# A change to a kernel

A Trainium2 kernel in Tile. Each change is traced through the code before it is run; then its result is given, and at the end why.

## The inputs

From the reference program:

~~~python
D_MODEL = 2048
BATCH = 1
SEQ = 512
DEPTH = 1
CTX_LEN = 256
GRID_W = 64
D_MIX = D_MODEL
D_GDN = D_MIX // 2
D_RWKV = D_MIX - D_GDN
GDN_HEAD = 128
GDN_HEADS = D_GDN // GDN_HEAD
RWKV_HEAD = 64
RWKV_HEADS = D_RWKV // RWKV_HEAD
CONV_K = 5
CHUNK = 64
LORA_W = 96
LORA_A = 96
EPS = 1e-6
GN_EPS = 64e-5
GDN_COLS = 4 * D_GDN + 4 * GDN_HEADS
RWKV_SHIFT_COLS = 3 * D_RWKV + 2 * LORA_W + 2 * LORA_A
RWKV_COLS = RWKV_SHIFT_COLS + D_RWKV
IN_COLS = GDN_COLS + RWKV_COLS
_first_inputs = first_inputs
_narrow_inputs = first_inputs
D_MIX_2 = D_MODEL
HEAD_DIM = 64
D_ATTN = D_MIX_2 // 2
D_CONV = D_MIX_2 - D_ATTN
N_Q_HEADS = D_ATTN // HEAD_DIM
N_KV_HEADS = 4
GQA_GROUP = N_Q_HEADS // N_KV_HEADS
D_KV = N_KV_HEADS * HEAD_DIM
WINDOW = 128
BLOCK = 128
CONV_WIDTH = 31
CONV_GROUPS = D_CONV // HEAD_DIM
N_BUCKETS = 32
MAX_DISTANCE = 128
LN_EPS = 1e-5
ALPHA = (2.0 * DEPTH) ** 0.25
BETA = (8.0 * DEPTH) ** -0.25
D_IN = sum(SPLIT_SIZES)
_first_inputs_2 = second_inputs
def setup_inputs(seed=0):
    out = dict(first_inputs(seed))
    for name, value in second_inputs(seed + 1).items():
        if name != "x":
            out[name + "_2"] = value
    return out
def setup_inputs(seed=0):
    import zlib
    import numpy as np
    out = dict(_drawn_inputs(seed))
    spreads = {}
    factors = {'sinks_2': 2.88, 'conv_b_2': 8.0}
    for name, (base, spread) in spreads.items():
        noise = np.random.default_rng([zlib.crc32(name.encode()), seed]).standard_normal(out[name].shape)
        drawn = base * np.exp(spread * noise) if base else spread * noise
        out[name] = jnp.asarray(drawn.astype(out[name].dtype))
    for name, factor in factors.items():
        out[name] = (out[name] * factor).astype(out[name].dtype)
    return out
~~~

## The kernel

This version passes the check below. Parts that the changes do not touch are left out, as marked.

~~~python
import functools
import math
from contextlib import ExitStack
import numpy as np
import concourse.bass as bass
import concourse.tile as tile
from concourse import mybir
FT = mybir.dt.float32
FR = mybir.dt.float32r
AF = mybir.ActivationFunctionType
OP = mybir.AluOpType
AX = mybir.AxisListType
PSUM = bass.MemoryType.PSUM
DRAM = bass.MemoryType.DRAM
P = 128
D = 2048
KT = 16
NX = 512
NCTX = 256
NTOK = NX + NCTX
EPS = 1e-6
NH = 8
KA = 13
def _pack(cols):
    off, pos, parts = {}, 0, []
    for name, a in cols:
        off[name] = pos
        pos += a.shape[1]
        parts.append(a)
    return np.ascontiguousarray(np.concatenate(parts, axis=1).astype(np.float32)), off
def _vec(a):
    return np.asarray(a).reshape(-1, P).T
def _pad(a, n):
    a = np.asarray(a)
    return np.concatenate([a, np.zeros((n - a.shape[0],) + a.shape[1:], a.dtype)], axis=0)
def _wtiles(w, k=D):
    kt = k // P
    n = w.shape[1] // P
    return np.ascontiguousarray(w.reshape(kt, P, n, P).transpose(2, 1, 0, 3))
VOFF = {}
def _rwkv_mask(d):
    s = np.arange(64)
    a = s[:, None] < s[None, :]
    r = (s[:, None] + s[None, :] <= 63) if d else (s[:, None] <= s[None, :])
    return np.tile(np.concatenate([a, r], axis=1), (2, 1)).astype(np.float32)
# ... lines 46 to 58 left out
class Acc:
    def __init__(self, tc):
        self.tc, self.first, self.after = tc, {}, None
    def __call__(self, out, lhsT, rhs, sync=False):
        half = out.start_partition() if callable(out.start_partition) else out.start_partition
        first = self.first.get(half)
        i = self.tc.nc.tensor.matmul(out, lhsT, rhs, start=first is None, stop=True, skip_group_check=True)
        if first is None:
            self.first[half] = i
        else:
            self.tc.add_manual_dep(i.ins, (self.after or first).ins.name, mybir.DependencyInfo(
                mybir.DependencyClass.Sync if sync else mybir.DependencyClass.NoSync, mybir.DependencyReason.DATA), reason="accumulates behind the first")
        return i
# ... lines 72 to 136 left out
    r0 = 4128
# ... lines 138 to 146 left out
        for c0 in (r0, r0 + 1024, r0 + 2048, r0 + 3456):
# ... lines 148 to 167 left out
def _mark(nc, label):
    pass
def build(tc, a, dbg=None):
    nc = tc.nc
    mark = lambda l: _mark(nc, l)
    tile_pool = functools.partial(tc.tile_pool, reuse_waits="tile")
    PE, V, S, G, SY = nc.tensor, nc.vector, nc.scalar, nc.gpsimd, nc.sync
    root = ExitStack()
    with root:
        cst = root.enter_context(tile_pool(name="cst", bufs=1))
        dram = root.enter_context(tile_pool(name="scr", bufs=1, space=DRAM))
        CO = VOFF["consts"]
        consts = cst.tile([P, a["consts"].shape[1]], FT, name="consts")
        vecs = {}
        def load_vecs(nm, pool, eng):
            vecs[nm] = pool.tile([P, a[nm].shape[1]], FT, name=nm)
            eng.dma_start(vecs[nm], a[nm])
        def cc(name, n=1):
            return consts[:, CO[name]:CO[name] + n]
        def vc(name, i=0, n=1):
            nm = next(v for v in vecs if name in VOFF[v])
            return vecs[nm][:, VOFF[nm][name] + i:VOFF[nm][name] + i + n]
        ident = cc("ident", P)
        ones = cc("ones").to_broadcast([P, P])
        y_scr = dram.tile([KT, P, NX], FT, name="y_scr")
        mh = cst.tile([P, 1], FT, name="mh")
        V.memset(mh, -0.5)
        def rsqrt_pow(out, in_, n):
            G.tensor_tensor(out, in_, mh[:in_.shape[0]].to_broadcast([in_.shape[0], n]), op=OP.pow)
        cacts = cst.tile([P, 2, KT], FT, name="cacts")
        ada = cst.tile([P, 3, KT], FT, name="ada")
        wpool = root.enter_context(tile_pool(name="w", bufs=3))
        cctx = ExitStack()
        hxp = cctx.enter_context(tile_pool(name="hx", bufs=1))
        actx = ExitStack()
        hctx = ExitStack()
        hcp = hctx.enter_context(tile_pool(name="hc", bufs=1, side="right"))
        hxh = [hxp.tile([P, NX], FR, name=f"hxh{k}") for k in range(KT)]
        hch = [hcp.tile([P, NCTX], FR, name=f"hch{k}") for k in range(KT)]
        hxl, hcl = [None] * KT, [None] * KT
        mm = [actx.enter_context(tile_pool(name="mps", bufs=2, space=PSUM))]
        def split_w(src):
            shape = list(src.shape)
            raw = wpool.tile(shape, FT, name="w_f", bufs=4)
            SY.dma_start(raw, src)
            wh = wpool.tile(shape, FR, name="w_h", bufs=2)
            wl = wpool.tile(shape, FR, name="w_l", bufs=2)
            S.activation(wh, raw, AF.Copy)
            G.tensor_tensor(wl, raw, wh, op=OP.subtract)
            return wh, wl
        lps = ExitStack()
        lp = lps.enter_context(tile_pool(name="lps", bufs=1, space=PSUM))
        with ExitStack() as ph:
            sb = ph.enter_context(tile_pool(name="n_sb", bufs=1))
# ... lines 222 to 224 left out
            th = sb.tile([P, 32], FT, name="c_th")
            cact = sb.tile([P, KT, 2], FT, name="cact")
# ... lines 227 to 234 left out
            crow = sb.tile([P, 2, D], FT, name="crow")
            junk = sb.tile([P, D], mybir.dt.bfloat16, name="n_junk")
            sjunk = sb.tile([P, D], mybir.dt.bfloat16, name="s_junk")
            for i in range(2):
                for g in range(4):
                    pc = mm[0].tile([P, 4, P], FT, name="pc", tag="mm")
# ... lines 241 to 243 left out
            xT = [hxp.tile([P, NX], FT, name=f"xT{k}", tag=f"hxl{k}") for k in range(KT)]
            cT = [hcp.tile([P, NCTX], FT, name=f"cT{k}", tag=f"hcl{k}") for k in range(KT)]
            def rows_t(t):
                xt = sb.tile([P, D], FT, name="xt", tag="big", bufs=7)
                SY.dma_start(xt, a["x"][(t - 2) * P:(t - 1) * P] if t >= 2 else a["ctx"][t * P:(t + 1) * P])
                ss = sb.tile([P, 1], FT, name="n_ss", bufs=2)
# ... lines 250 to 253 left out
                for g in range(4):
                    pt = mm[0].tile([P, 4, P], FT, name="px", tag="mm")
# ... lines 256 to 260 left out
            mod = sb.tile([P, 2, KT, 2], FT, name="mod")
            bg = sb.tile([P, KT], FT, name="bg")
            V.tensor_scalar(bg, vc("b_ada", KT, KT), 1.0, None, op0=OP.add)
            lx = [lp.tile([P, NX], FT, name=f"lx{i}") for i in range(4)]
            lc = [lp.tile([P, 2, NCTX], FT, name=f"lc{i}") for i in range(2)]
            lca = [Acc(tc), Acc(tc)]
            def dots(t, out):
                wt = sb.tile([P, D], FT, name="wt", tag="big", bufs=7)
                SY.dma_start(wt, a["w_ada_t"][t])
                for i in range(2):
                    V.scalar_tensor_tensor(junk, wt, 1.0, crow[:, i, :], op0=OP.mult, op1=OP.mult, accum_out=out[:, i:i + 1])
            def mod_dots(kt):
                dots(kt, mod[:, 1, kt])
                V.tensor_scalar(mod[:, 1, kt, :], mod[:, 1, kt, :], bg[:, kt:kt + 1], vc("norm_g", kt), op0=OP.add, op1=OP.mult)
                if kt % 4 == 3:
                    dots(KT + kt // 4, mod[:, 0, kt])
                    V.tensor_scalar(mod[:, 0, kt, :], mod[:, 0, kt, :], vc("b_ada", kt), None, op0=OP.add)
            def shift_cols(b):
                pa = mm[0].tile([2, NX], FT, name="pa", tag="mm")
                for q in range(4):
                    wk = sb.tile([P, 4, 384], FT, name="wk", tag="big", bufs=7, padded_shape=[P, 4, 512])
# ... lines 282 to 288 left out
                ar = sb.tile([2, NX], FT, name="ar")
                V.tensor_copy(ar[:, :384], pa[:, :384])
                pt = mm[0].tile([P, 3, 2], FT, name="pt", tag="mm")
# ... lines 292 to 294 left out
            for kt in range(KT):
# ... lines 296 to 300 left out
                for i, (src, hi, lo, pool, n) in enumerate(((xT, hxh, hxl, hxp, NX), (cT, hch, hcl, hcp, NCTX))):
                    hf = sb.tile([P, n], FT, name=f"hf{i}", bufs=2)
# ... lines 303 to 305 left out
                    lo[kt] = pool.tile([P, n], FR, name=f"h{nm}l{kt}", tag=f"h{nm}l{kt}")
# ... lines 307 to 311 left out
        lora_scr = dram.tile([2, 2, 96, NTOK], FT, name="lora_scr")
        def in_proj(wt, x=True, ctx=True, pace=ExitStack):
            px = mm[0].tile([P, NX], FT, name="mm") if x else None
            pc = mm[0].tile([P, NX], FT, name="mm") if ctx else None
# ... lines 316 to 325 left out
            return px, pc
        def shift_ranges(first, half_at):
            if not half_at:
                return [(0, P, first)]
            r = [(0, half_at, 0)]
            s0 = half_at
            while s0 < P:
                step = 32 if s0 % 64 else 64
                r.append((s0, s0 + step, 1))
                s0 += step
            return r
# ... lines 337 to 356 left out
        omu = cst.tile([P, 28], FT, name="omu")
# ... lines 358 to 360 left out
        gk = gsb.enter_context(tile_pool(name="gk", bufs=1))
        consts_a = gk.tile([P, a["consts_a"].shape[1]], FT, name="consts_a")
        S.dma_start(consts_a, a["consts_a"])
        load_vecs("vecs_a", gk, S)
        ga = gsb.enter_context(tile_pool(name="ga", bufs=1))
        gtmp = ExitStack()
        gp = gtmp.enter_context(tile_pool(name="g0", bufs=1))
        gates = gp.tile([P, 6, 32], FT, name="gates")
        for i in range(4):
            px, pc = lx[i], lc[i // 2][:, i % 2]
            m = vc("mu", 24 + i)
            dst = ga.tile([96, NTOK], FT, name="lo", tag="t3", bufs=4)
# ... lines 373 to 377 left out
            if i == 0:
                graw = ga.tile([P, NTOK], FT, name="graw", tag="t3", bufs=4)
# ... lines 380 to 382 left out
        gps = gsb.enter_context(tile_pool(name="gps", bufs=2, space=PSUM))
        pg = gps.tile([P, 6, 32], FT, name="pg", tag="g")
# ... lines 385 to 388 left out
        def gt(name, pool=None):
            return (pool or gp).tile([P, 6, 2, 8], FT, name=name)
# ... lines 391 to 394 left out
        V.tensor_tensor(su, su, sx, op=OP.min)
        S.activation(su, su, AF.Exp)
        V.tensor_scalar(sv, su, 2.0, None, op0=OP.add)
        V.reciprocal(sv, sv)
        V.tensor_tensor(su, su, sv, op=OP.mult)
        V.tensor_tensor(sv, su, su, op=OP.mult)
# ... lines 401 to 403 left out
        V.scalar_tensor_tensor(sw, sw, 1.0, su, op0=OP.add, op1=OP.mult)
        V.tensor_scalar(sw, sw, 2.0, None, op0=OP.mult)
        V.scalar_tensor_tensor(sx, sx, 0.0, sw, op0=OP.max, op1=OP.add)
        alog = gp.tile([P, 16], FT, name="alog")
# ... lines 408 to 413 left out
        V.tensor_scalar(beta, beta, 0.5, 0.5, op0=OP.mult, op1=OP.add)
        NR = 6
        rst = gp.tile([8, NTOK], FT, name="rst")
# ... lines 417 to 420 left out
        for d in range(2):
            rows = gp.tile([8, NR, NTOK], FT, name=f"rows{d}")
            for g0 in range(0, 6, 4):
                n = min(4, 6 - g0)
                pr = gps.tile([8, 4, P], FT, name="pr", tag="g")
# ... lines 426 to 432 left out
            tot = gp.tile([8, 12, 4], FT, name="tot")
# ... lines 434 to 443 left out
            E = r4[:, 3]
# ... lines 445 to 454 left out
            for r in range(NR):
                pr = gps.tile([P, 6, 8], FT, name="prt", tag="g")
# ... lines 457 to 464 left out
        gp = gsb.enter_context(tile_pool(name="g1", bufs=1))
        bstate = gsb.enter_context(tile_pool(name="g2", bufs=1))
        cps = gsb.enter_context(tile_pool(name="cps", bufs=2, space=PSUM))
        DG = bstate.tile([P, 32, 32], FT, name="DG")
        G.memset(DG, 0.0)
        PW = NTOK + 6
        def gdn_head(h):
            mark(f"g{h} inproj")
            ws = {}
            for i, nm in enumerate(("k", "v", "q", "z")):
                ws[nm] = in_proj(a["w_in"][4 * h + i], ctx=nm in "kv")
                px, pc = ws[nm]
                if nm == "z":
                    zt = ga.tile([P, NX], FT, name="zt", tag="z", bufs=2)
                    zth = ga.tile([P, NX], FT, name="zth", tag="t3", bufs=4)
# ... lines 480 to 482 left out
                raw = ga.tile([P, PW], FT, name="raw", tag="t3", bufs=4)
# ... lines 484 to 495 left out
                acc = ga.tile([P, PW], FT, name="acc", tag="t3", bufs=4)
# ... lines 497 to 499 left out
                th = ga.tile([P, PW], FT, name="th", tag="t3", bufs=4)
                S.activation(th[:, :n], acc[:, :n], AF.Tanh, scale=0.5)
                ws[nm] = (acc, th)
                if nm == "k":
                    KQ = ga.tile([P, 1280], FT, name="KQ", bufs=2)
# ... lines 505 to 508 left out
                elif nm == "v":
                    V2 = ga.tile([P, PW], FT, name="V2", tag="t3", bufs=4)
# ... lines 511 to 518 left out
            pss = gps.tile([P, 10], FT, name="pss", tag="g")
            for c0, src in ((0, kc2), (2, kqx[:, :, 0]), (6, kqx[:, :, 1])):
                n = src.shape[1]
                sq = gp.tile([P, 4, P], FT, name="sq")
# ... lines 523 to 526 left out
            ssv = gp.tile([P, 10], FT, name="ssv", bufs=2)
            rn = gp.tile([P, 10], FT, name="rn", bufs=2)
            V.tensor_scalar(ssv, pss, 4 * EPS, None, op0=OP.add)
            rsqrt_pow(rn, ssv, 10)
            nkh = gp.tile([P, 6], FT, name="nkh", bufs=2)
            V.scalar_tensor_tensor(nkh, ssv[:, :6], 0.5, rn[:, :6], op0=OP.mult, op1=OP.mult)
            rk2 = gp.tile([P, 6], FT, name="rk2", bufs=2)
            V.tensor_tensor(rk2, rn[:, :6], rn[:, :6], op=OP.mult)
            bb = gp.tile([P, 6, 2], FT, name="bb", bufs=2)
            V.tensor_tensor(bb, beta[:, :, :, h], rk2.rearrange("p (c o) -> p c o", o=1).to_broadcast([P, 6, 2]), op=OP.mult)
            nb = gp.tile([P, 6, 2], FT, name="nb", bufs=2)
            V.tensor_scalar(nb, bb, -1.0, None, op0=OP.mult)
            be = gp.tile([P, 6, 2], FT, name="be", bufs=2)
            V.tensor_tensor(be, bb, etl[:, :, :, h], op=OP.mult)
            Kt = gp.tile([P, 6, P], FT, name="Kt", bufs=2)
            nkV = gp.tile([P, 6, P], FT, name="nkV", bufs=2)
            for c0, n in ((0, 4), (4, 2)):
                pt = gps.tile([P, 4, P], FT, name="ptk", tag="g")
# ... lines 545 to 547 left out
                pt = gps.tile([P, 4, P], FT, name="ptv", tag="g")
# ... lines 549 to 554 left out
            AT = gp.tile([P, 12, P], FT, name="AT", bufs=2)
            at = [gp.tile([P, 4, P], FT, name=f"at{d}", bufs=2) for d in range(2)]
            Qe = [gp.tile([P, 4, P], FT, name=f"Qe{d}", bufs=2) for d in range(2)]
            for c in range(6):
                pg = gps.tile([P, 4, P], FT, name="pgm", tag="g")
# ... lines 560 to 565 left out
                for d in range(2):
                    dm = gp.tile([P, P], FT, name="dm", bufs=2)
# ... lines 568 to 575 left out
                    if c >= 2:
                        V.tensor_tensor(at[d][:, c - 2, :], pg[:, 1, :], dm, op=OP.mult)
                        eg = gp.tile([P, P], FT, name="eg", bufs=2)
# ... lines 579 to 585 left out
            oacc = gp.tile([P, 4, P], FT, name="oacc")
            st = [None, None]
            for i in range(6):
                for d in range(2):
                    c = i if d == 0 else (1 - i if i < 2 else 7 - i)
                    pch = cps.tile([P, 3, P], FT, name="pch")
                    if st[d] is None:
                        R = nkV[:, c, :]
                    else:
                        PE.matmul(pch[:, 0, :], Kc(c), st[d], start=True, stop=True)
                        R = gp.tile([P, P], FT, name="R", bufs=2)
                        V.scalar_tensor_tensor(R, pch[:, 0, :], neg[:, c, d, h:h + 1], nkV[:, c, :], op0=OP.mult, op1=OP.add)
                    PE.matmul(pch[:, 1, :], Xc(d, c), R, start=True, stop=True)
                    if i < 5:
                        We = gp.tile([P, P], FT, name="We", bufs=2)
                        S.activation(We, pch[:, 1, :], AF.Copy, scale=be[:, c, d:d + 1])
                        PE.matmul(pch[:, 2, :], Kt[:, c, :], We, start=True, stop=True)
                        ns = gp.tile([P, P], FT, name="ns", tag=f"ns{d}", bufs=2)
# ... lines 604 to 607 left out
                    if c >= 2:
                        Wb = gp.tile([P, P], FT, name="Wb", bufs=2)
                        V.tensor_scalar(Wb, pch[:, 1, :], bb[:, c, d:d + 1], None, op0=OP.mult)
                        po = gps.tile([P, P], FT, name="po", tag="o", bufs=1)
# ... lines 612 to 620 left out
            oss = gp.tile([P, 4], FT, name="oss")
            osq = gp.tile([P, P], mybir.dt.bfloat16, name="osq")
            for c in range(4):
                S.activation(osq, oacc[:, c, :], AF.Square, accum_out=oss[:, c:c + 1])
            qs = gp.tile([P, 4], FT, name="qs")
# ... lines 626 to 632 left out
            pt = gps.tile([P, 4, P], FT, name="pto", tag="o", bufs=1)
# ... lines 634 to 638 left out
        gdng = gk.tile([P, 1], FT, name="gdng")
        V.tensor_scalar(gdng, vc("gdn_g"), 0.5, None, op0=OP.mult)
        def lanes_solve(L, tmp):
            n = L.shape[0]
            U = L.rearrange("l t s -> l s t")
            for k in range(30, 0, -1):
                r, c, nc_ = slice(0, k), slice(k + 1, 32), 31 - k
                t = tmp[:, :k * nc_].rearrange("l (r c) -> l r c", c=nc_)
                V.tensor_tensor(t, U[:, r, k:k + 1].to_broadcast([n, k, nc_]), U[:, k:k + 1, c].to_broadcast([n, k, nc_]), op=OP.mult)
                V.tensor_tensor(U[:, r, c], U[:, r, c], t, op=OP.add)
            V.memset(L.rearrange("l t s -> l (t s)")[:, ::33], 1.0)
        def flip_back(dst, src):
            for c0, n in ((0, 4), (4, 2)):
                pt = gps.tile([P, 4, P], FT, name="ptf", tag="i", bufs=1)
                for c in range(n):
                    PE.transpose(pt[:, c, :], src[:, c0 + c, :], ident)
                S.activation(dst[:, c0:c0 + n, :], pt[:, :n, :], AF.Copy)
        def invert(AT):
            flip_back(AT[:, 6:], AT[:, 6:])
            blk = lambda b: slice(32 * b, 32 * b + 32)
            L = gp.tile([P, 32, 32], FT, name="L")
# ... lines 660 to 667 left out
            XT = L.rearrange("l t s -> l (t s)")[:, :768].rearrange("p (j t) -> p j t", j=12)
# ... lines 669 to 673 left out
            Y = DG[:, 12:24]
            for be in range(2):
                f, s = blk(2 * be), blk(2 * be + 1)
                py = gps.tile([P, 12, 32], FT, name="py", tag="i", bufs=1)
# ... lines 678 to 680 left out
                px_ = gps.tile([P, 12, 32], FT, name="pxo", tag="i", bufs=1)
# ... lines 682 to 689 left out
            for j0 in (0, 6):
                py = gps.tile([P, 6, 64], FT, name="py2", tag="i", bufs=1)
# ... lines 692 to 694 left out
                px_ = gps.tile([P, 6, 64], FT, name="pxo2", tag="i", bufs=1)
# ... lines 696 to 699 left out
        mix_scr = {nm: dram.tile([8, P, n], FT, name="mix_" + nm) for nm, n in (("r", NX), ("k", NTOK), ("v", NTOK), ("z", NX))}
        def rwkv_kinds(which, p):
            if which == "r":
                x = [(0, P, "left")] if p < 6 else [(0, 96, "left"), (96, P, "right")] if p == 6 else [(0, P, "right")]
                return x, [(0, P, "prev")]
            if which == "k":
                x = [(0, P, "right")] if p < 5 else [(0, 64, "right"), (64, P, "up")] if p == 5 else [(0, P, "up")]
                c = [(0, P, "prev")] if p < 5 else [(0, 64, "prev"), (64, P, "next")] if p == 5 else [(0, P, "next")]
                return x, c
            x = [(0, P, "up")] if p < 4 else [(0, 32, "up"), (32, 64, "down"), (64, P, "down")] if p == 4 else [(0, P, "down")]
            return x, [(0, P, "next")]
        def rwkv_proj(p, pool, ctx, pace=ExitStack, **slot):
            mark(f"rp{p}")
            for i, nm in enumerate("rkvz"):
                if ctx and nm in "rz":
                    continue
                px, pc = in_proj(a["w_in"][32 + 4 * p + i], x=not ctx, ctx=ctx, pace=pace)
                n, t = NCTX if ctx else NX, 8 * i + p
                m = pool.tile([P, n], FT, name="m" + nm, **slot)
                if nm == "z":
                    zth = pool.tile([P, NX], FT, name="mzth", **slot)
                    S.activation(zth, px, AF.Tanh, scale=0.5)
                    V.scalar_tensor_tensor(m, zth, 1.0, px, op0=OP.add, op1=OP.mult)
                else:
                    kx, kc = rwkv_kinds(nm, p)
                    shift_mix(m, m, px, pc[:, :NCTX] if ctx else None, vc("mu", t), omu[:, t:t + 1], kx, kc)
                o = 0 if ctx or nm in "rz" else NCTX
                SY.dma_start(mix_scr[nm][p, :, o:o + n], m)
        xT_scr = dram.tile([KT, P, NX], FT, name="xT_scr")
        def transpose_x(kt):
            xin = ga.tile([P, 4, P], FT, name="xin", tag="t3", bufs=4)
            SY.dma_start(xin, a["x"].rearrange("(t p) c -> p t c", p=P)[:, :, kt * P:(kt + 1) * P])
            pt = gps.tile([P, 4, P], FT, name="ptx", tag="g")
            for t in range(4):
                PE.transpose(pt[:, t, :], xin[:, t, :], ident)
            xo = ga.tile([P, NX], FT, name="xo", tag="t3", bufs=4)
            S.activation(xo, pt.rearrange("p t c -> p (t c)"), AF.Copy)
            SY.dma_start(xT_scr[kt], xo)
# ... lines 738 to 748 left out
        if dbg == "gdn":
            with tile_pool(name="dbg", bufs=1) as dp:
                for i in range(nheads):
                    o = dp.tile([P, NX], FT, name="o")
# ... lines 753 to 760 left out
        r0 = rsb.enter_context(tile_pool(name="r0", bufs=1, side="right"))
        gsb.close()
        actx.close()
        rp = rsb.enter_context(tile_pool(name="r1", bufs=1))
        mm[0] = rsb.enter_context(tile_pool(name="mps2", bufs=2, space=PSUM))
        gps = rsb.enter_context(tile_pool(name="rps", bufs=2, space=PSUM))
        cps = rsb.enter_context(tile_pool(name="rcps", bufs=2, space=PSUM))
        C0 = float(-0.5 * np.exp(-0.5))
        rst64 = r0.tile([P, NTOK // 3], mybir.dt.bfloat16, name="rst64")
# ... lines 770 to 772 left out
        ka1 = r0.tile([P, 8], FT, name="ka1")
# ... lines 774 to 776 left out
        consts_r = r0.tile([P, a["consts_r"].shape[1]], FT, name="consts_r")
# ... lines 778 to 781 left out
        NC = 12
# ... lines 783 to 785 left out
        def t3(name, n=NTOK):
            return r0.tile([P, n], FT, name=name, tag="t3", bufs=8)
        def t2(name):
            return rp.tile([P, NX], FT, name=name, tag="t2", bufs=2)
        def pg_(shape, name):
            return gps.tile(shape, FT, name=name, tag="g", bufs=2)
        def rwkv_pair(p):
            mark(f"r{p} k2")
            kk_ = t3("kmix")
            SY.dma_start(kk_, mix_scr["k"][p])
            vv = t3("vmix")
            SY.dma_start(vv, mix_scr["v"][p])
            rr = t2("rmix")
            SY.dma_start(rr, mix_scr["r"][p])
            k2, k2r = t3("k2"), t3("k2r")
            V.tensor_scalar(k2, kk_, vc("k_k", p), None, op0=OP.mult)
            sq = k2r
            S.activation(sq, kk_, AF.Square, scale=vc("k_k", p))
            pss = pg_([P, 6, 2], "rpss")
            for c in range(6):
                PE.matmul(pss[:, c, :], sq[:, c * P:(c + 1) * P], bcol, start=True, stop=True, skip_group_check=True)
            rk2 = rp.tile([P, 6, 2], FT, name="rrk2")
            V.tensor_scalar(rk2, pss, -2.0, -2.0 * EPS, op0=OP.mult, op1=OP.add)
            V.reciprocal(rk2, rk2)
            rk2b = t3("rk2b").rearrange("p (c h t) -> p c h t", c=6, h=2)
            V.tensor_copy(rk2b, rk2.rearrange("p c (h o) -> p c h o", o=1).to_broadcast([P, 6, 2, 64]))
            rk2b = rk2b.rearrange("p c h t -> p c (h t)")
            for c0, n in ((0, 2), (2, 4)):
                pb = pg_([P, 4, P], "rpb")
                for c in range(n):
                    PE.transpose(pb[:, c, :], rk2b[:, c0 + c, :], ident)
                sl = slice(c0 * P, (c0 + n) * P)
                V.tensor_tensor(k2r[:, sl], k2[:, sl], pb[:, :n, :].rearrange("p c t -> p (c t)"), op=OP.mult)
            ksum = t2("ksum")
            oa = rp.tile([P, NX], FT, name="oa").rearrange("p (m h t) -> p m h t", m=4, h=2)
            for d in range(2):
                rwkv_dir(p, d, kk_, k2, k2r, vv, rr, ksum, oa)
            mark(f"r{p} out")
            bv = rwkv_pair.bv
            zt = rp.tile([P, NX], FT, name="rzt")
            SY.dma_start(zt, mix_scr["z"][p])
            oa8 = oa.rearrange("p m h t -> p (m h) t")
            mean = rp.tile([P, 8], FT, name="gmean")
            var = rp.tile([P, 8], FT, name="gvar")
            osq = rp.tile([P, NX], FT, name="rosq").rearrange("p (m t) -> p m t", m=8)
            bc8 = lambda t: t.rearrange("p (j o) -> p j o", o=1).to_broadcast([P, 8, 64])
            V.tensor_reduce(mean, oa8, axis=AX.X, op=OP.add)
            V.tensor_scalar(mean, mean, 1.0 / 64, None, op0=OP.mult)
            V.tensor_tensor(oa8, oa8, bc8(mean), op=OP.subtract)
            S.activation(osq, oa8, AF.Square)
            V.tensor_reduce(var, osq, axis=AX.X, op=OP.add)
            V.tensor_scalar(var, var, 1.0 / 64, 64e-5, op0=OP.mult, op1=OP.add)
            rsqrt_pow(var, var, 8)
            V.tensor_tensor(oa8, oa8, bc8(var), op=OP.mult)
            pt = cps.tile([P, 4, P], FT, name="rpto", tag="pU")
            for m in range(4):
                PE.transpose(pt[:, m, :], oa[:, m].rearrange("p h t -> p (h t)"), ident)
            yt = rp.tile([P, NX], FT, name="ryt", tag="rosq")
            S.activation(yt, pt.rearrange("p m t -> p (m t)"), AF.Identity, scale=vc("gn", p), bias=vc("gn", 8 + p))
            G.tensor_tensor(yt, yt, bv, op=OP.add)
            G.tensor_tensor(yt, yt, zt, op=OP.mult)
            S.dma_start(y_scr[8 + p], yt)
        def rwkv_dir(p, d, kk_, k2, k2r, vv, rr, ksum, oa):
            mark(f"r{p}{d} prep")
            rv = (lambda t: t[:, :, ::-1]) if d else (lambda t: t)
            A = rp.tile([P, 20, 64], FT, name="A", bufs=2)
            Gt = rp.tile([P, 20, 2, 64], FT, name="Gt", bufs=2)
            bk = rp.tile([P, NC, P], FT, name="bk", bufs=2)
            UV = rp.tile([P, NC, 2, 64], FT, name="UV", bufs=2)
            WC = rp.tile([P, NC, 2], FT, name="WC", bufs=2)
            wup = rp.tile([96, 2, P], FT, name="wup", bufs=2)
# ... lines 857 to 892 left out
            BK = rp.tile([P, NC, 2, 64], FT, name="BK")
# ... lines 894 to 919 left out
            L = rp.tile([64, 32, 32], FT, name="rL")
            T = rp.tile([64, 32, 32], FT, name="rT")
# ... lines 922 to 928 left out
            YT = L.rearrange("l t s -> l (t s)")[:, :768].rearrange("p (j t) -> p j t", j=24)
# ... lines 930 to 942 left out
            v00 = rp.tile([P, P], FT, name="v00", tag="wup", bufs=2)
# ... lines 944 to 951 left out
            GS = rp.tile([P, NC, 2, 64], FT, name="GS", bufs=2)
# ... lines 953 to 963 left out
            if d:
# ... lines 965 to 967 left out
                bv = rwkv_pair.bv = rp.tile([P, NX], FT, name="bv")
                V.scalar_tensor_tensor(bv, vv[:, NCTX:], 0.5, pb, op0=OP.mult, op1=OP.mult)
            mark(f"r{p}{d} lvl")
            for j0 in (0, 12):
                py = gps.tile([P, 12, 32], FT, name="rpy", tag="l")
# ... lines 973 to 975 left out
                py = gps.tile([P, 12, 32], FT, name="rpx", tag="l")
# ... lines 977 to 980 left out
            for c0 in range(0, NC, 4):
                pt = gps.tile([P, 4, 2, 64], FT, name="rmx", tag="l")
# ... lines 983 to 988 left out
            for i in range(NC):
                c = step_chunk[d][i]
                pU = cps.tile([P, 2, 64], FT, name="pU", tag="pU")
# ... lines 992 to 996 left out
                if i < NC - 1:
# ... lines 998 to 1000 left out
                    for h, hp_ in enumerate(halves):
                        step = acc(pU[64:, h], bk[:, c, hp_], UV[:, i, h, :])
                    steps.append(step.ins)
                    V.tensor_tensor(GS[64:, i + 1], pU[64:], WC[64:, i].rearrange("p (h o) -> p h o", o=1).to_broadcast([64, 2, 64]), op=OP.mult)
            mark(f"r{p}{d} o")
            po = cps.tile([P, 4, 2, 64], FT, name="rpo", tag="pU")
# ... lines 1007 to 1018 left out
        steps = []
        class Pace:
            def __init__(self, per_step):
                self.per_step, self.first, self.n = per_step, max(0, len(steps) - 46), 0
            def __call__(self):
                i = self.first + self.n // self.per_step
                self.n += 1
                return tc.issue_after(steps[min(i, len(steps) - 1)])
        for p in range(1, min(2, npairs)):
            rwkv_proj(p, r0, False, tag="mix", bufs=2)
        for p in range(npairs):
            with tc.high_priority(offset=4000):
                rwkv_pair(p)
            if p + 2 < npairs:
                rwkv_proj(p + 2, r0, False, Pace(4), tag="mix", bufs=2)
        mark("fill ada")
        spare = ["hxh13", "hxh14", "hxl14", "hxh15", "hxl15"]
        def ada_cols(acc, wts, wsrc, cvec):
            for k in range(KT):
                wt = wts(k)
                SY.dma_start(wt, wsrc[k])
                sc = cvec[:, k:k + 1]
                if k == 0:
                    V.tensor_scalar(acc, wt, sc, None, op0=OP.mult)
                else:
                    V.scalar_tensor_tensor(acc, wt, sc, acc, op0=OP.mult, op1=OP.add)
        for b in range(12):
            acc = hxp.tile([P, 512], FT, name="aacc", tag=spare[0])
            ada_cols(acc, lambda k: hxp.tile([P, 512], FT, name="awt", tag=spare[1 + k % 4]),
                     a["w_ada_g"][b] if b < 4 else a["w_ada_2"][b - 4], cacts[:, min(b // 4, 1)])
            pm = gps.tile([P, 4], FT, name="pm", tag="g", bufs=2)
            for j in range(4):
                PE.matmul(pm[:, j:j + 1], acc[:, j * P:(j + 1) * P], cc("ones"), start=True, stop=True, skip_group_check=True)
            V.tensor_copy(ada[:, b // 4, 4 * (b % 4):4 * (b % 4) + 4], pm)
        mark("fill out")
        def load_y(yf, k, pool):
            S.dma_start(yf, y_scr[k])
            hxh[k] = pool.tile([P, NX], FR, name=f"hxh{k}")
            hxl[k] = pool.tile([P, NX], FR, name=f"hxl{k}")
            S.activation(hxh[k], yf, AF.Copy)
            G.tensor_tensor(hxl[k], yf, hxh[k], op=OP.subtract)
        def out_cols(po, w, k0, k1, pace=ExitStack):
            for q in range(k0, k1, 4):
                n = min(4, k1 - q)
                wh, wl = split_w(w[:, q - k0:q - k0 + n, :])
                for k in range(n):
                    for i, (w_, h_) in enumerate(((wh, hxh), (wl, hxh), (wh, hxl))):
                        with pace():
                            PE.matmul(po, w_[:, k, :], h_[q + k], start=(q + k == k0 and i == 0), stop=(q + k == k1 - 1 and i == 2))
        part_scr = dram.tile([KT, P, NX], FT, name="part_scr")
        pace = Pace(6)
        pace.first -= 46 * 1
        for k in range(KA):
            load_y(r0.tile([P, NX], FT, name="yf", tag="mix", bufs=2), k, hxp)
        for n in range(KT):
            po = mm[0].tile([P, NX], FT, name="mm")
            out_cols(po, a["w_out_a"][n], 0, KA, pace)
            pe = r0.tile([P, NX], FT, name="pe", tag="mix", bufs=2)
            S.activation(pe, po, AF.Copy)
# ... lines 1078 to 1080 left out
        if dbg == "rwkv":
            with tile_pool(name="dbg", bufs=1) as dp:
                for i in range(npairs):
                    o = dp.tile([P, NX], FT, name="o")
# ... lines 1085 to 1089 left out
        lp = late.enter_context(tile_pool(name="late", bufs=1))
        load_vecs("vecs2", lp, S)
        hxp = late.enter_context(tile_pool(name="hx2", bufs=1))
        x1_scr = dram.tile([KT, P, NX], FT, name="x1_scr")
        cph = ExitStack()
        cp = cph.enter_context(tile_pool(name="c1", bufs=1))
        ops = cph.enter_context(tile_pool(name="ops", bufs=2, space=PSUM))
        gate = lp.tile([P, KT], FT, name="gate1")
        mod2 = lp.tile([P, 2, KT], FT, name="mod2")
        V.tensor_tensor(gate, ada[:, 0], vc("b_ada_g", 0, KT), op=OP.add)
        V.tensor_tensor(mod2.rearrange("p a k -> p (a k)"), ada[:, 1:].rearrange("p a k -> p (a k)"), vc("b_ada_2", 0, 2 * KT), op=OP.add)
        fs = lp.tile([P, KT], FT, name="fs")
        V.scalar_tensor_tensor(fs, mod2[:, 1], 1.0, vc("fng", 0, KT), op0=OP.add, op1=OP.mult)
        for k in range(KA, KT):
            load_y(cp.tile([P, NX], FT, name="yf", bufs=3), k, cp)
        X1 = [cp.tile([P, NX], FT, name=f"X1_{n}") for n in range(KT)]
        pss = ops.tile([P, 4], FT, name="pss", bufs=1)
        acc = Acc(tc)
        sq = {}
        for n in range(KT):
            part = cp.tile([P, NX], FT, name="part", bufs=3)
            SY.dma_start(part, part_scr[n])
            xt = cp.tile([P, NX], FT, name="xt", bufs=3)
            SY.dma_start(xt, xT_scr[n])
            po = ops.tile([P, NX], FT, name="po", tag="o", bufs=4)
# ... lines 1115 to 1117 left out
            sq[n] = cp.tile([P, NX], FT, name="sq", bufs=4)
# ... lines 1119 to 1123 left out
        rs = cp.tile([P, 4], FT, name="rs")
        V.tensor_scalar(rs, pss, 1.0 / D, EPS, op0=OP.mult, op1=OP.add)
        rsqrt_pow(rs, rs, 4)
        prs = ops.tile([P, 4, P], FT, name="prs", bufs=1)
        for t in range(4):
            PE.transpose(prs[:, t, :], rs[:, t:t + 1].to_broadcast([P, P]), ident)
        rsb = cp.tile([P, NX], FT, name="rsb")
        S.activation(rsb, prs.rearrange("p t c -> p (t c)"), AF.Copy)
        for kt in range(KT):
            V.tensor_tensor(X1[kt], X1[kt], rsb, op=OP.mult)
            hf = cp.tile([P, NX], FT, name="h2f", bufs=2)
            V.tensor_scalar(hf, X1[kt], fs[:, kt:kt + 1], mod2[:, 0, kt:kt + 1], op0=OP.mult, op1=OP.add)
            hxh[kt] = hxp.tile([P, NX], FR, name=f"hxh{kt}")
            hxl[kt] = hxp.tile([P, NX], FR, name=f"hxl{kt}")
# ... lines 1138 to 1143 left out
        if dbg == "x1":
            with tile_pool(name="dbg", bufs=1) as dp:
                for i in range(KT):
                    o = dp.tile([P, NX], FT, name="o", bufs=2)
# ... lines 1148 to 1151 left out
        dp = dph.enter_context(tile_pool(name="d1", bufs=1))
        atx = ExitStack()
        at_ = atx.enter_context(tile_pool(name="d2", bufs=1))
        dpx = ExitStack()
        mm[0] = dpx.enter_context(tile_pool(name="mps3", bufs=3, space=PSUM))
        dps = dpx.enter_context(tile_pool(name="dps", bufs=2, space=PSUM))
        w2 = a["w_in_2"]
        mark("D bias")
        rel = at_.tile([33, 16], FT, name="rel")
        S.dma_start(rel, a["rel_bias"])
        oneh = at_.tile([33, 384], FT, name="oneh")
        S.dma_start(oneh, a["onehot"])
        bscr = dram.tile([16, P * 384], FT, name="bscr")
        bias = at_.tile([P, 16, 256], FT, name="bias")
        pb = dps.tile([16, 384], FT, name="pbias", tag="g")
        PE.matmul(pb, rel, oneh, start=True, stop=True)
        brow = at_.tile([16, 384], FT, name="brow")
# ... lines 1169 to 1173 left out
        def f2(name):
            return dp.tile([P, NX], FT, name=name, tag="f2", bufs=6)
        def silu2(px, name, pool_tile):
            th = f2(name + "th")
            S.activation(th, px, AF.Tanh, scale=0.5)
            V.scalar_tensor_tensor(pool_tile, th, 1.0, px, op0=OP.add, op1=OP.mult)
            return pool_tile
        mark("D glu")
        CW = 30
        uc = [dp.tile([P, NX], FT, name=f"uc{t}") for t in range(8)]
        for t in range(8):
            pa, pb = [mm[0].tile([P, NX], FT, name="mm") for _ in range(2)]
# ... lines 1186 to 1194 left out
            up = at_.tile([P, NX + CW], FT, name="up", bufs=2)
# ... lines 1196 to 1203 left out
        kd = [at_.tile([P, NX], FT, name=f"kd{i}") for i in range(4)]
        vt = [at_.tile([P, 4, P], FT, name=f"vt{i}") for i in range(2)]
        for i in range(2):
# ... lines 1207 to 1209 left out
            pt = dps.tile([P, 4, P], FT, name="ptv2", tag="g")
# ... lines 1211 to 1223 left out
        def ln_sum():
            acc = dp.tile([P, NX], FT, name="vsum")
            G.tensor_tensor(acc, uc[0], uc[1], op=OP.add)
            for t in range(2, 8):
                G.tensor_tensor(acc, acc, uc[t], op=OP.add)
            st["acc"] = acc
        def ln_mean():
            pm = dps.tile([P, NX], FT, name="csump", tag="g")
            PE.matmul(pm, ones, st["acc"], start=True, stop=True)
            st["row"] = dp.tile([P, NX], FT, name="crow")
            S.activation(st["row"], pm, AF.Copy, scale=1.0 / 1024)
            st["vsum"] = dp.tile([P, NX], FT, name="vsum")
            ln_centre(0, 4)
        def ln_centre(t0, t1):
            for t in range(t0, t1):
                G.tensor_tensor(uc[t], uc[t], st["row"], op=OP.subtract)
                if t == 0:
                    S.activation(st["vsum"], uc[t], AF.Square)
                else:
                    sq = f2("csq")
                    S.activation(sq, uc[t], AF.Square)
                    G.tensor_tensor(st["vsum"], st["vsum"], sq, op=OP.add)
        def ln_var():
            pm = dps.tile([P, NX], FT, name="pvar", tag="g")
            for t in range(4):
                PE.matmul(pm[:, t:t + 1], st["vsum"][:, t * P:(t + 1) * P], cc("ones"), start=True, stop=True, skip_group_check=True)
            cv = dp.tile([P, 4], FT, name="cv")
            V.tensor_scalar(cv, pm[:, :4], 1.0 / 1024, 1e-5, op0=OP.mult, op1=OP.add)
            rsqrt_pow(cv, cv, 4)
            pm = dps.tile([P, 4, P], FT, name="pvar2", tag="g")
            for t in range(4):
                PE.transpose(pm[:, t, :], cv[:, t:t + 1].to_broadcast([P, P]), ident)
            S.activation(st["row"], pm.rearrange("p t c -> p (t c)"), AF.Copy)
        def ln_out(t0, t1):
            for t in range(t0, t1):
                G.tensor_tensor(uc[t], uc[t], st["row"], op=OP.mult)
                V.tensor_scalar(uc[t], uc[t], vc("cln_g", t), vc("cln_b", t), op0=OP.mult, op1=OP.add)
                th = f2("clth")
                S.activation(th, uc[t], AF.Tanh, scale=0.5)
                V.scalar_tensor_tensor(uc[t], th, 1.0, uc[t], op0=OP.add, op1=OP.mult)
                V.tensor_scalar(uc[t], uc[t], 0.5, None, op0=OP.mult)
                ph_[t] = dp.tile([P, NX], FR, name=f"pwh{t}")
                pl_[t] = dp.tile([P, NX], FR, name=f"pwl{t}")
                S.activation(ph_[t], uc[t], AF.Copy)
                G.tensor_tensor(pl_[t], uc[t], ph_[t], op=OP.subtract)
        ln_steps = [ln_sum, ln_mean, lambda: ln_centre(4, 8), ln_var, lambda: ln_out(0, 3), lambda: ln_out(3, 6), lambda: ln_out(6, 8)]
        SB = (0, 128, 384, 640, 896)
        for t in range(8):
            px, _ = in_proj(w2[20 + t], ctx=False)
            qt = at_.tile([P, NX], FT, name="qt", bufs=2)
            S.activation(qt, px, AF.Copy, scale=0.125)
            px, _ = in_proj(w2[28 + t], ctx=False)
            sg = silu2(px, "sg", dp.tile([P, NX], FT, name="sg", bufs=2))
            po = dps.tile([P, NX], FT, name="po", tag="o", bufs=1)
            kv = t // 2
            for j in range(2):
                h = 2 * t + j
                half = slice(64 * j, 64 * j + 64)
                s = at_.tile([P, 896], FT, name="s", bufs=2)
                for g in range(2):
                    pss = dps.tile([P, 512], FT, name="pss", tag="s")
# ... lines 1285 to 1295 left out
                m = at_.tile([P, 4], FT, name="m", bufs=2)
# ... lines 1297 to 1300 left out
                den = at_.tile([P, 2, 4], FT, name="den", bufs=2)
# ... lines 1302 to 1310 left out
                pT = at_.tile([P, 7, P], FT, name="pT", bufs=2)
                for c0, n in ((0, 4), (4, 3)):
                    pt = dps.tile([P, 4, P], FT, name="ptp", tag="g")
# ... lines 1314 to 1331 left out
        yp = dph.enter_context(tile_pool(name="d3", bufs=1))
        yh, yl = [None] * KT, [None] * KT
        def split_y(y, k, hi, lo):
            yh[k], yl[k] = hi, lo
            S.activation(hi, y, AF.Copy)
            G.tensor_tensor(lo, y, hi, op=OP.subtract)
        for t in range(8):
            px, _ = in_proj(w2[36 + t], ctx=False)
            sg = silu2(px, "sgc", dp.tile([P, NX], FT, name="sg", bufs=2))
            pp = mm[0].tile([P, NX], FT, name="mm")
# ... lines 1342 to 1350 left out
            split_y(yc, 8 + t, dp.tile([P, NX], FR, name=f"yh{8 + t}", tag=f"uc{t}"), yp.tile([P, NX], FR, name=f"yl{8 + t}"))
            for k in range(2 * t, min(2 * t + 2, 8)):
                ya = f2("yl")
                SY.dma_start(ya, y_scr[k])
                split_y(ya, k, yp.tile([P, NX], FR, name=f"yh{k}"), yp.tile([P, NX], FR, name=f"yl{k}"))
        mark("E")
        dpx.close()
        eps_ = dph.enter_context(tile_pool(name="eps", bufs=2, space=PSUM))
        big = lambda name, tag: hxp.tile([P, 512], FT, name=name, tag=tag)
        small = lambda name, tag: dp.tile([P, 512], FT, name=name, tag=tag)
# ... lines 1361 to 1364 left out
        bst = dp.tile([P, 4, 4, 6], FT, name="bst")
        def gate_row(b):
            acc = small("aacc", "pwl0")
            ada_cols(acc, lambda k: small("awt", f"pwl{1 + k % 3}"), a["w_ada_2"][8 + b], cacts[:, 1])
            bias = small("gbias", "pwl4")
            S.dma_start(bias, a["b_rows"][0:1, 512 * b:512 * b + 512].to_broadcast([P, 512]))
            pr = eps_.tile([P, 512], FT, name="pgate", tag="g")
            PE.matmul(pr, ones, acc, start=True, stop=True)
            out = small("gate", f"pwl{5 + b % 2}")
            V.tensor_tensor(out, pr, bias, op=OP.add)
            return out
        def evac(b, t, po, gate):
            xr = eps_.tile([P, 4, P], FT, name="xr", tag="g")
# ... lines 1378 to 1382 left out
            if b == 3:
                mv = dp.tile([P, 3], FT, name="mv", bufs=2)
# ... lines 1385 to 1393 left out
        for b, ts in ((0, range(4)), (1, range(4)), (2, range(4)), (3, (0, 1)), (3, (2, 3))):
            po = {t: eps_.tile([P, 512], FT, name="po", tag="o", bufs=6) for t in ts}
# ... lines 1396 to 1411 left out
def kernel(**inputs):
# ... lines 1413 to 1416 left out
    for name, arr in host_layout(inputs).items():
        arr = np.ascontiguousarray(arr)
        arrays["in_" + name] = arr
        aps[name] = nc.dram_tensor("in_" + name, arr.shape, mybir.dt.from_np(arr.dtype), kind="ExternalInput").ap()
    aps["out"] = nc.dram_tensor("out_0", (NX, D), FT, kind="ExternalOutput").ap()
# ... lines 1422 to 1426 left out
~~~

## The check

Each version is built for the chip and then run in the instruction-level simulator with its race detector on. The run must end, and the outputs must be finite and agree with the reference within bounds. A version can fail by a data race, a semaphore race, a deadlock, NaN or inf, wrong values, a read of memory that it has not written, or a refusal by the build. The simulator fills memory that was never written with NaN and refuses most reads of bytes that still belong to an earlier tile. Tile gives a tile its slot at its first write; tiles of one tag take their slots in the order in which the code first writes them, while other ready work may be reordered; a deadlock over slots is found when the kernel is built. The race detector takes semaphore waits and drains, with what follows from them, as order. Queue order serves between TensorE's matmuls and transposes, except in the row-tile case below; on another engine it does not order a compute instruction's write after an earlier compute instruction's read, whatever the distance. It also counts as data races, when nothing orders them, two engines on one PSUM bank and 32-partition quadrant, reads included; two matmuls from different row tiles of one tiling mode into one bank and quadrant; and two Pool instructions in which different Q7 cores both read or both write the same 16 partitions, the cores being counted from each operand's start partition. A wait on an engine's compute instruction covers its earlier compute instructions. Most reads of SBUF or PSUM bytes last written under another tensor's name are refused, padding included.

## Change 1, to the kernel above

~~~diff
--- before.py
+++ after.py
@@ -822,8 +822,6 @@
                 rwkv_dir(p, d, kk_, k2, k2r, vv, rr, ksum, oa)
             mark(f"r{p} out")
             bv = rwkv_pair.bv
-            zt = rp.tile([P, NX], FT, name="rzt")
-            SY.dma_start(zt, mix_scr["z"][p])
             oa8 = oa.rearrange("p m h t -> p (m h) t")
             mean = rp.tile([P, 8], FT, name="gmean")
             var = rp.tile([P, 8], FT, name="gvar")
@@ -834,13 +832,15 @@
             V.tensor_tensor(oa8, oa8, bc8(mean), op=OP.subtract)
             S.activation(osq, oa8, AF.Square)
             V.tensor_reduce(var, osq, axis=AX.X, op=OP.add)
+            zt = rp.tile([P, NX], FT, name="rzt", tag="rosq")
+            SY.dma_start(zt, mix_scr["z"][p])
             V.tensor_scalar(var, var, 1.0 / 64, 64e-5, op0=OP.mult, op1=OP.add)
             rsqrt_pow(var, var, 8)
             V.tensor_tensor(oa8, oa8, bc8(var), op=OP.mult)
             pt = cps.tile([P, 4, P], FT, name="rpto", tag="pU")
             for m in range(4):
                 PE.transpose(pt[:, m, :], oa[:, m].rearrange("p h t -> p (h t)"), ident)
-            yt = rp.tile([P, NX], FT, name="ryt", tag="rosq")
+            yt = oa.rearrange("p m h t -> p (m h t)")
             S.activation(yt, pt.rearrange("p m t -> p (m t)"), AF.Identity, scale=vc("gn", p), bias=vc("gn", 8 + p))
             G.tensor_tensor(yt, yt, bv, op=OP.add)
             G.tensor_tensor(yt, yt, zt, op=OP.mult)
@@ -1001,7 +1001,8 @@
                     for h, hp_ in enumerate(halves):
                         step = acc(pU[64:, h], bk[:, c, hp_], UV[:, i, h, :])
                     steps.append(step.ins)
-                    V.tensor_tensor(GS[64:, i + 1], pU[64:], WC[64:, i].rearrange("p (h o) -> p h o", o=1).to_broadcast([64, 2, 64]), op=OP.mult)
+                    state = V.tensor_tensor(GS[64:, i + 1], pU[64:], WC[64:, i].rearrange("p (h o) -> p h o", o=1).to_broadcast([64, 2, 64]), op=OP.mult)
+                    states.append(state.ins)
             mark(f"r{p}{d} o")
             po = cps.tile([P, 4, 2, 64], FT, name="rpo", tag="pU")
             acc = Acc(tc)
@@ -1016,40 +1017,54 @@
             else:
                 S.activation(oa, po, AF.Copy)
         npairs = {"rwkv": 2}.get(dbg, 8)
-        steps = []
+        steps, states = [], []
         class Pace:
             def __init__(self, per_step):
                 self.per_step, self.first, self.n = per_step, max(0, len(steps) - 46), 0
             def __call__(self):
-                i = self.first + self.n // self.per_step
+                i = self.first + int(self.n / self.per_step)
                 self.n += 1
                 return tc.issue_after(steps[min(i, len(steps) - 1)])
+        def gate_sums(wts, wsrc, cvec, pace=ExitStack):
+            acc = None
+            for k in range(KT):
+                wt = wts(k)
+                SY.dma_start(wt, wsrc(k))
+                with pace():
+                    if acc is None:
+                        V.tensor_scalar(wt, wt, cvec[:, k:k + 1], None, op0=OP.mult)
+                    else:
+                        V.scalar_tensor_tensor(wt, wt, cvec[:, k:k + 1], acc, op0=OP.mult, op1=OP.add)
+                acc = wt
+            return acc
+        def ada_cols(c0, n, wts, pool, tag, pace=ExitStack):
+            mark("fill ada")
+            b, sl = c0 // 512, slice(c0 % 512, c0 % 512 + n)
+            w = a["w_ada_g"][b] if b < 4 else a["w_ada_2"][b - 4]
+            acc = gate_sums(wts, lambda k: w[k, :, sl], cacts[:, min(b // 4, 1)], pace)
+            pm = pool.tile([P, 4], FT, name="pm", tag=tag)
+            for j in range(n // P):
+                PE.matmul(pm[:, j:j + 1], acc[:, j * P:(j + 1) * P], cc("ones"), start=True, stop=True, skip_group_check=True)
+            ada_flat = ada.rearrange("p a k -> p (a k)")
+            V.tensor_copy(ada_flat[:, c0 // P:(c0 + n) // P], pm[:, :n // P])
+        class Beside:
+            def __init__(self):
+                self.first, self.n = max(0, len(states) - 22), 0
+            def __call__(self):
+                i = self.first + int(self.n / 1.5)
+                self.n += 1
+                return tc.issue_after(states[min(i, len(states) - 1)])
+        early = (2,1,2,1,2,2)
         for p in range(1, min(2, npairs)):
             rwkv_proj(p, r0, False, tag="mix", bufs=2)
         for p in range(npairs):
             with tc.high_priority(offset=4000):
                 rwkv_pair(p)
+            beside = Beside()
+            for i in range(early[p] if p < len(early) else 0):
+                ada_cols(256 * (sum(early[:p]) + i), 256, lambda k: rp.tile([P, 256], FT, name="awt", bufs=4), gps, "l", beside)
             if p + 2 < npairs:
                 rwkv_proj(p + 2, r0, False, Pace(4), tag="mix", bufs=2)
-        mark("fill ada")
-        spare = ["hxh13", "hxh14", "hxl14", "hxh15", "hxl15"]
-        def ada_cols(acc, wts, wsrc, cvec):
-            for k in range(KT):
-                wt = wts(k)
-                SY.dma_start(wt, wsrc[k])
-                sc = cvec[:, k:k + 1]
-                if k == 0:
-                    V.tensor_scalar(acc, wt, sc, None, op0=OP.mult)
-                else:
-                    V.scalar_tensor_tensor(acc, wt, sc, acc, op0=OP.mult, op1=OP.add)
-        for b in range(12):
-            acc = hxp.tile([P, 512], FT, name="aacc", tag=spare[0])
-            ada_cols(acc, lambda k: hxp.tile([P, 512], FT, name="awt", tag=spare[1 + k % 4]),
-                     a["w_ada_g"][b] if b < 4 else a["w_ada_2"][b - 4], cacts[:, min(b // 4, 1)])
-            pm = gps.tile([P, 4], FT, name="pm", tag="g", bufs=2)
-            for j in range(4):
-                PE.matmul(pm[:, j:j + 1], acc[:, j * P:(j + 1) * P], cc("ones"), start=True, stop=True, skip_group_check=True)
-            V.tensor_copy(ada[:, b // 4, 4 * (b % 4):4 * (b % 4) + 4], pm)
         mark("fill out")
         def load_y(yf, k, pool):
             S.dma_start(yf, y_scr[k])
@@ -1070,7 +1085,12 @@
         pace.first -= 46 * 1
         for k in range(KA):
             load_y(r0.tile([P, NX], FT, name="yf", tag="mix", bufs=2), k, hxp)
+        spare = ["hxh13", "hxh14", "hxl14", "hxh15", "hxl15", "hxl13"]
+        na = n_early = sum(early) // 2
         for n in range(KT):
+            while na < 12 and (na - n_early) * KT <= n * (14 - n_early):
+                ada_cols(512 * na, 512, lambda k: hxp.tile([P, 512], FT, name="awt", tag=spare[k % 6]), mm[0], "mm")
+                na += 1
             po = mm[0].tile([P, NX], FT, name="mm")
             out_cols(po, a["w_out_a"][n], 0, KA, pace)
             pe = r0.tile([P, NX], FT, name="pe", tag="mix", bufs=2)
@@ -1364,8 +1384,7 @@
         lnb = [small(f"lnb{b}", f"pwh{4 + b}") for b in range(4)]
         bst = dp.tile([P, 4, 4, 6], FT, name="bst")
         def gate_row(b):
-            acc = small("aacc", "pwl0")
-            ada_cols(acc, lambda k: small("awt", f"pwl{1 + k % 3}"), a["w_ada_2"][8 + b], cacts[:, 1])
+            acc = gate_sums(lambda k: small("awt", f"pwl{k % 4}"), lambda k: a["w_ada_2"][8 + b, k], cacts[:, 1])
             bias = small("gbias", "pwl4")
             S.dma_start(bias, a["b_rows"][0:1, 512 * b:512 * b + 512].to_broadcast([P, 512]))
             pr = eps_.tile([P, 512], FT, name="pgate", tag="g")
~~~

### Trace

1. The diff, hunk by hunk.
- Hunk 1 removes the early `zt` tile (tag `rzt`) and its load.
- Hunk 2 reloads `zt` under tag `rosq` after the `var` reduce; `yt` becomes a view of `oa`.
- Hunk 3 records the `GS` update in `states`.
- Hunk 4 adds `states`, float division in `Pace`, `gate_sums` (in-place chain), a new `ada_cols` (tile `pm`, write to `ada_flat`), `Beside`, and `early`. Early calls use `rp` tag `awt` ([P,256], bufs=4) and `gps` tag `l`. The old ada loop goes.
- Hunk 5 adds `spare` with `hxl13` and runs the remaining blocks in the `n` loop, on `hxp` tags and `mm[0]` tag `mm`.
- Hunk 6 makes `gate_row` use `gate_sums` on `pwl0..3`.

2. Does `zt` wait for ever on the `rosq` slot? `rp` has bufs=1. `osq` is written by `S.activation(osq, oa8, AF.Square)` and last read by `V.tensor_reduce(var, osq, ...)`. That read comes before `SY.dma_start(zt, ...)` in the code. `zt` is last read by `G.tensor_tensor(yt, yt, zt, ...)`. The next pair's `osq` waits on that read, which depends only on pair p. Both tiles are 2048 bytes a partition. The DMA fills all 512 columns under the name `rzt` before the read. The chain is linear.

3. Does `yt` overwrite `oa` before it is consumed? The four transposes read `oa[:, m]` into `pt`. The activation reads all of `pt` and writes `oa`, so it follows every transpose through `pt`. `oa` is a rearranged [P,512] tile and the view back is contiguous. The two Pool ops and `S.dma_start(y_scr[8 + p], yt)` use the same partitions as before. The next pair's first `oa` write, `S.activation(oa, po, AF.Copy)`, must now wait for that store. The store needs nothing from pair p+1, so the added wait costs only time.

4. SBUF space in `rp`. Tag `rzt` (2048 bytes) goes. Tag `awt` adds 4 × 256 × 4 = 4096 bytes, a net 2048 bytes a partition. Several tiles of this phase are in left-out lines, so the total cannot be formed. `spare` tags already hold [P,512] tiles of 4 bytes.

5. Are all 48 columns of `ada` written once? `early` sums to 10.
- p=0: c0 = 0, 256. p=1: 512. p=2: 768, 1024. p=3: 1280. p=4: 1536, 1792. p=5: 2048, 2304. p=6 and 7: none.
- c0=0 gives b=0, `sl` 0:256, columns 0:2.
- c0=1792 gives b=3, `sl` 256:512, columns 14:16, `w_ada_g[3]`, `cacts[:, 0]`.
- c0=2304 gives b=4, `sl` 256:512, columns 18:20, `w_ada_2[0]`, `cacts[:, 1]`.
- Late loop: `n_early` = 5, condition (na−5)·16 ≤ 9n. na=5 runs at n=0, 6 at n=2, 7 at n=4, 8 at n=6 (48 ≤ 54), 9 at n=8 (64 ≤ 72), 10 at n=9 (80 ≤ 81), 11 at n=11 (96 ≤ 99).
- These cover columns 20:48. The old index was (b//4)·16 + 4·(b%4) = 4b, and the new one is 512b/128 = 4b.
The first read of `ada`, `V.tensor_tensor(gate, ada[:, 0], ...)`, follows the loop and finds every column written.

6. Does `gate_sums` give the same sum with enough slots? At k=0, wt0 = wt0·c0. At k=1, wt1 = wt1·c1 + wt0. At k=15, wt15 holds the full sum, in the same order of addition as before. Step k needs two live tiles, k−1 and k. With four `awt` slots, tile 4 reuses tile 0's slot after step 1 reads it. Tile 15 is read by the matmuls, and its slot is free after them. With `spare[k % 6]`, k=15 lands in `hxh15`, and neighbours always differ in tag. All SBUF inputs start at partition 0. The output equals an input exactly, with no partial overlap.

7. Is `hxl13` free? It last held `hxl[13]`, read by `in_proj`; those lines are left out. The last `rwkv_proj` is traced at p=5, before the late loop. `load_y` refills only k = 0..12 in `hxp`, and k = 13..15 goes to `cp`. Nothing printed reads the old `hxl13` tile after the new write, as for the other five tags.

8. Does `pm` on tag `l` close a cycle? The call gives no `bufs`, as with `rpy`, `rpx` and `rmx`, so the tag has the pool's two slots. `pm` is padded to one bank and adds none: `mm` 2, `g` 2, `l` 2, `pU` 2 make 8. By code order, pair p's `pm` tiles are first written after pair p's `l` tiles and before pair p+1's. `pm` depends on the ada chain. That chain depends on its DMAs, on `awt` slots, and through `Beside` on `states`. `Beside()` is built after `rwkv_pair(p)`, which appended 11 × 2 = 22 states, so `first` = 22p. n runs to 31, int(31/1.5) = 20, and the edge lands on a state of pair p itself. Every edge points to an instruction traced earlier. `pm` is released by its `V.tensor_copy`, which needs only the matmuls. Pair p+1's `rpy` can be delayed but not blocked.

9. Is the `Beside` edge on the right engine? `states` are VectorE instructions, and the block inside `pace()` traces one VectorE instruction. The DMA is outside the block. `Pace` with `int(n / per_step)` equals `n // per_step` for n ≥ 0 and per_step 4 or 6.

10. `pm` columns and bank. The Trainium skill, PSUM — Partial Sum Buffer, states that a first matmul clears the bank's written bits and not its data. With `start=True` on column 1, column 0 keeps its value, and nothing accumulates. The copy reads `pm[:, :n // P]`: columns 0:2 early and 0:4 late, exactly those written. It depends on the last matmul, and a wait on that covers the earlier ones.

11. `pm` on tag `mm`, two slots. At n=0 the order is `pm`, `po`; at n=1 `po`; at n=2 `pm`, `po`. `pm` frees at its copy and `po` at `S.activation(pe, po, AF.Copy)`. Live tiles have separate banks, so VectorE on `pm` and ScalarE on `po` do not collide. In the removed block every wait concerned `aacc`, `awt` and `pm`, which go with it.

12. `gate_row`: k=15 gives `pwl3`, which is read by `PE.matmul(pr, ones, acc, ...)`. `gbias` uses `pwl4` and `gate` uses `pwl5` and `pwl6`, which are disjoint tags. `[8 + b, k]` selects the same [P,512] slice as `[8 + b][k]`.

13. No fault follows from the printed lines. The open item is the 2 KiB growth of `rp`, whose total cannot be summed. The riskiest new access is the write of `yt` over `oa`, closed by the activation's read of `pt`, which follows all four transposes. Next is `pm` in tag `l`, closed by step 8's findings that every edge points to an instruction traced earlier and that `pm` is released by its `V.tensor_copy`, which needs only the matmuls. The version is expected to pass.

Verdict before the run: it passes the check (chance of passing: 77 in 100).

### Result

The version passed the check.

## Why change 1 passed

A near version deadlocked:

~~~text
DeadlockException: Deadlock detected!
Tile rosq_12674 (needed by I-12678, InstActivation from kernel.py::835) is waiting for a slot of tag 'rosq' (without tag= or offset=, a tile's tag is its name) of pool 'r1' (bufs=1); all of that tag's slots are held by rzt_12670.
Tile A_14615 (needed by I-14649, InstTensorCopy from kernel.py::891) is waiting for a slot of tag 'A' (without tag= or offset=, a tile's tag is its name) of pool 'r1' (bufs=2); all of that tag's slots are held by A_13191, A_13638.
[cut]
~~~

From that version to this one (the hunks that bear on the fault; 4 others are left out):

~~~diff
--- before.py
+++ after.py
@@ -823,6 +823,4 @@
             mark(f"r{p} out")
             bv = rwkv_pair.bv
-            zt = rp.tile([P, NX], FT, name="rzt", tag="rosq")
-            SY.dma_start(zt, mix_scr["z"][p])
             oa8 = oa.rearrange("p m h t -> p (m h) t")
             mean = rp.tile([P, 8], FT, name="gmean")
@@ -835,4 +833,6 @@
             S.activation(osq, oa8, AF.Square)
             V.tensor_reduce(var, osq, axis=AX.X, op=OP.add)
+            zt = rp.tile([P, NX], FT, name="rzt", tag="rosq")
+            SY.dma_start(zt, mix_scr["z"][p])
             V.tensor_scalar(var, var, 1.0 / 64, 64e-5, op0=OP.mult, op1=OP.add)
             rsqrt_pow(var, var, 8)
~~~

The weakest place is the single slot of tag `rosq` in pool `r1` (bufs=1), which `zt` now shares with `osq`. By the rule stated with the check, tiles of one tag are first written in code order, so `zt`, whose last reader needs `osq`, has to be first written after `osq`. The placement does this: `zt = rp.tile([P, NX], FT, name="rzt", tag="rosq")` and its load stand after `V.tensor_reduce(var, osq, axis=AX.X, op=OP.add)`, the last read of `osq`. The slot passes from `osq` to `zt` and then to the next pair's `osq`. `yt` left the tag for a view of `oa`, so `G.tensor_tensor(yt, yt, zt, op=OP.mult)` needs only one `rosq` tile.

The near version loads `zt` right after `bv = rwkv_pair.bv`, before the Square. Its message says `rosq_12674`, needed by the activation I-12678, waits for the slot held by `rzt_12670`. From the code, `zt` is released only by the final multiply, which needs `yt`, which needs the transposes of `oa`, which need `var`, which needs `osq`. That is a cycle, found at build time, so no program exists. The wait of `A_14615` is likely a consequence; the message is cut. Moving only these two lines was not run.

On a chip. No chip run of this version is shown, and a pass in the simulator leaves that open.

The trace in hindsight. The forecast was right, and step 2 decided it: the reduce that last reads `osq` precedes the load of `zt`, the very order the near version lacks. Step 13 ranked the write over `oa` and tag `l` as riskiest; the near run puts the tag `rosq` first. The pass settles step 4's open doubt: the net 2048 bytes in `rp` fit. Step 7 rested on left-out `in_proj` lines for `hxl13`. Step 8 took two slots for tag `l` from the pool default, and its 22 states a pair leans on the `i < NC - 1` branch, part of which is left out.

To carry over. When a change moves a tile onto the tag of another tile and that tag has one slot, check that the tile first written in the code can be released without the other (it can where its last read stands in the code before the other's first write and needs nothing of the other), and that no instruction needs both tiles alive.
